# A change to a kernel

A Trainium2 kernel in Tile for eight cores. Each change is traced through the code before it is run; then its result is given, and at the end why.

## The inputs

From the reference program:

~~~python
D_MODEL = 1024
BATCH = 1
SEQ = 256
DEPTH = 2
CHUNK = 64
WINDOW = 128
WIN_CHUNKS = WINDOW // CHUNK
WIN_KEYS = WIN_CHUNKS * CHUNK
ATTN_WIDTH = D_MODEL // 2
POOL_WIDTH = D_MODEL - ATTN_WIDTH
HEAD_DIM = 64
N_Q_HEADS = ATTN_WIDTH // HEAD_DIM
N_KV_HEADS = 2
Q_PER_KV = N_Q_HEADS // N_KV_HEADS
KV_WIDTH = N_KV_HEADS * HEAD_DIM
POOL_WINDOWS = (2, 4, 8, 16)
N_POOL_GROUPS = len(POOL_WINDOWS)
POOL_GROUP_WIDTH = POOL_WIDTH // N_POOL_GROUPS
IN_WIDTH = ATTN_WIDTH + 2 * KV_WIDTH + POOL_WIDTH
D_FF = 2816
N_EXPERTS = 8
TOP_K = 2
N_DENSE = (DEPTH + 1) // 2
N_MOE = DEPTH // 2
RMS_EPS = 1e-6
kernel_name = "hybrid_swa_sink_pool_moe_sandwich"
_drawn_inputs = setup_float32
def setup_float32(seed: int = 0) -> dict:
    key = jax.random.key(0)
    ks = jax.random.split(key, 20)
    f = jnp.float32
    def nrm(k, shape, fan_in):
        return jax.random.normal(k, shape, f) * (fan_in ** -0.5)
    def gain(k, shape):
        return 1.0 + 0.1 * jax.random.normal(k, shape, f)
    return {
        "x": jax.random.normal(ks[0], (BATCH, SEQ, D_MODEL), f),
        "pre_mix_gain": gain(ks[1], (DEPTH, D_MODEL)),
        "w_in": nrm(ks[2], (DEPTH, D_MODEL, IN_WIDTH), D_MODEL),
        "attn_sinks": jax.random.normal(ks[3], (DEPTH, N_Q_HEADS), f),
        "pool_w": nrm(ks[4], (DEPTH, N_POOL_GROUPS, POOL_GROUP_WIDTH, POOL_GROUP_WIDTH), POOL_GROUP_WIDTH),
        "pool_scale": gain(ks[5], (DEPTH, POOL_WIDTH)),
        "attn_out_gain": gain(ks[6], (DEPTH, ATTN_WIDTH)),
        "pool_out_gain": gain(ks[7], (DEPTH, POOL_WIDTH)),
        "w_out": nrm(ks[8], (DEPTH, D_MODEL, D_MODEL), D_MODEL),
        "post_mix_gain": gain(ks[9], (DEPTH, D_MODEL)),
        "pre_ffn_gain": gain(ks[10], (DEPTH, D_MODEL)),
        "post_ffn_gain": gain(ks[11], (DEPTH, D_MODEL)),
        "dense_w_gate": nrm(ks[12], (N_DENSE, D_MODEL, D_FF), D_MODEL),
        "dense_w_up": nrm(ks[13], (N_DENSE, D_MODEL, D_FF), D_MODEL),
        "dense_w_down": nrm(ks[14], (N_DENSE, D_FF, D_MODEL), D_FF),
        "moe_router": nrm(ks[15], (N_MOE, D_MODEL, N_EXPERTS), D_MODEL),
        "moe_w_gate": nrm(ks[16], (N_MOE, N_EXPERTS, D_MODEL, D_FF), D_MODEL),
        "moe_w_up": nrm(ks[17], (N_MOE, N_EXPERTS, D_MODEL, D_FF), D_MODEL),
        "moe_w_down": nrm(ks[18], (N_MOE, N_EXPERTS, D_FF, D_MODEL), D_FF),
    }
def setup_float32(seed=0):
    import zlib
    import numpy as np
    out = dict(_drawn_inputs(seed))
    spreads = {}
    factors = {}
    for name, (base, spread) in spreads.items():
        noise = np.random.default_rng([zlib.crc32(name.encode()), seed]).standard_normal(out[name].shape)
        drawn = base * np.exp(spread * noise) if base else spread * noise
        out[name] = __import__('jax').numpy.asarray(drawn.astype(out[name].dtype))
    for name, factor in factors.items():
        out[name] = (out[name] * factor).astype(out[name].dtype)
    return out
def setup_inputs():
    return {k: jnp.asarray(v).astype(jnp.bfloat16) for k, v in setup_float32(0).items()}
~~~

## The kernel

This version passes the check below.

~~~python
import ml_dtypes
import numpy as np
from concourse import bass, mybir
BF = mybir.dt.bfloat16
F16 = mybir.dt.float16
F32 = mybir.dt.float32
ACT = mybir.ActivationFunctionType
ALU = mybir.AluOpType
AX = mybir.AxisListType
C8 = ("core_a", "core_b", "hbm")
G8 = [list(range(8))]
EPS = 1e-6
CAP = 128
CAP_LOW = 96
FF = 2816
ASC = 2.0**-6
def input_shard_spec():
    return {
        "pool_w": (None, ("core_a", "core_b"), None, "hbm"),
        "pool_scale": (None, C8),
        "attn_sinks": (None, C8),
        "dense_w_gate": (None, None, C8),
        "dense_w_up": (None, None, C8),
        "dense_w_down": (None, C8, None),
        "moe_w_gate": (None, C8, None, None),
        "moe_w_up": (None, C8, None, None),
        "moe_w_down": (None, C8, None, None),
    }
def _tables():
    p = np.arange(128)
    bias = np.full((8, 128, 512), -1e30, np.float32)
    for h in range(8):
        slope = 2.0 ** -(h + 1)
        for a, off in ((0, 0), (1, 256)):
            nk = 128 if a == 0 else 256
            t = a * 128 + p[:, None]
            s = np.arange(nk)[None, :]
            n = t // 64
            ok = (s // 64 == n) | (s // 64 == n - 1)
            bias[h, :, off : off + nk] = np.where(ok, -slope * np.abs(t - s), -1e30)
    pt = np.zeros((8, 128, 384), np.float32)
    for c in range(8):
        w = (2, 4, 8, 16)[c // 2]
        t = np.arange(256)
        cnt = np.minimum(t + 1, w)
        m = ((t[None, :] - t[:, None] >= 0) & (t[None, :] - t[:, None] < w)) / cnt[None, :]
        m = m - np.eye(256)
        pt[c, :, 0:256] = m[0:128, :]
        pt[c, :, 256:384] = m[128:256, 128:256]
    c16 = np.zeros((128, 128 + 64 + 128), np.float32)
    c16[:, 0:128] = np.eye(128)
    for a in range(2):
        for i in range(16):
            c16[p % 16 == i, 128 + a * 32 + a * 16 + i] = 1.0 / ASC
    c16[:, 192:] = np.arange(128)[None, :] - 512
    cb = np.zeros((128, 258), np.float32)
    cb[:, 0:2] = (p[:, None] // 64) == np.arange(2)[None, :]
    cb[:, 2:130] = (p[:, None] < p[None, :]) - 512.0 * np.eye(128)
    cb[:, 130:] = ((p[:, None] % 32) == (p[None, :] % 32)) / 1024.0
    return (
        bias.astype(ml_dtypes.bfloat16),
        pt.astype(np.float16),
        c16.astype(np.float16),
        cb.astype(ml_dtypes.bfloat16),
        (np.arange(4)[:, None] == p[None, :] // 32).astype(ml_dtypes.bfloat16),
    )
def kernel(tc, ins, outs):
    nc = tc.nc
    out = outs[0]
    tb_bias, tb_pt, tb_16, tb_b, tb_j = [nc.inline_tensor(t, name=f"tab{i}") for i, t in enumerate(_tables())]
    pid = nc.sync.partition_id()
    with tc.sbuf_pool(name="sb", bufs=1) as sb, tc.psum_pool(name="ps", bufs=1) as ps, tc.manual_schedule():
        def bank(k, name, dt=F32, cols=512):
            return ps.tile([128, cols], dt, name=name, tag=f"b{k}")
        nc.scalar.preload_act_table_set("natural_log_exp_and_others")
        zt = sb.tile([128, 512], BF, name="zt")
        nc.vector.memset(zt[:], 0.0)
        ones = sb.tile([128, 128], BF, name="ones")
        nc.gpsimd.memset(ones[:], 1.0)
        epst = sb.tile([128, 1], F32, name="epst")
        nc.vector.memset(epst[:], EPS)
        eps4 = sb.tile([128, 4], F32, name="eps4")
        nc.vector.memset(eps4[:, 0:3], 0.0)
        nc.vector.memset(eps4[:, 3:4], EPS)
        def after(dma, ins):
            tc.add_manual_dep(
                dma.ins, ins.ins.name, mybir.DependencyInfo(mybir.DependencyClass.Sync, mybir.DependencyReason.DATA), reason="pacing"
            )
        x0 = sb.tile([128, 2, 1024], BF, name="x0", tag="big", bufs=2)
        xsrc = ins["x"][0].rearrange("(a p) d -> p a d", p=128)
        nc.sync.dma_start(out=x0[:, 0], in_=xsrc[:, 0])
        nc.scalar.dma_start(out=x0[:, 1], in_=xsrc[:, 1])
        c16 = sb.tile([128, 320], F16, name="c16")
        nc.scalar.dma_start(out=c16[:], in_=tb_16[:, :])
        ident = c16[:, 0:128]
        iota = c16[:, 192:320]
        gr = sb.tile([24, 128], BF, name="gr")
        gpy = sb.tile([128, 24], F32, name="gpy")
        nc.scalar.dma_start(out=gr[0:8], in_=ins["pre_mix_gain"][0].rearrange("(k p) -> k p", p=128))
        nc.gpsimd.dma_start(out=gr[8:24, 0:64], in_=ins["attn_out_gain"].rearrange("l (r p) -> (l r) p", p=64))
        nc.gpsimd.dma_start(out=gr[8:24, 64:128], in_=ins["pool_out_gain"].rearrange("l (r p) -> (l r) p", p=64))
        def load_win(l):
            w = sb.tile([128, 8, 320], BF, name=f"win{l}", tag="win", bufs=2)
            src = ins["w_in"][l].rearrange("(k p) f -> p k f", p=128)
            nc.sync.dma_start(out=w[:, :, 0:64], in_=src[:, :, bass.ds(pid * 64, 64)])
            win.append(w)
            def rest():
                d = nc.sync.dma_start(out=w[:, :, 64:128], in_=src[:, :, bass.ds((pid // 4) * 64 + 512, 64)])
                nc.sync.dma_start(out=w[:, :, 128:192], in_=src[:, :, bass.ds((pid // 4) * 64 + 640, 64)])
                nc.sync.dma_start(out=w[:, :, 192:320], in_=src[:, :, bass.ds((pid // 2) * 128 + 768, 128)])
                return d
            return rest
        def load_wout(l):
            w = sb.tile([128, 8, 1024], BF, name=f"wout{l}", tag="wout")
            wout.append(w)
            src = ins["w_out"][l].rearrange("(b r p) f -> b p r f", b=2, p=64)
            def part(q0, q1):
                return [
                    nc.sync.dma_start(out=w[b * 64 : (b + 1) * 64, q * 2 : q * 2 + 2], in_=src[b, :, q * 2 : q * 2 + 2])
                    for q in range(8)
                    for b in range(2)
                    if q0 <= q * 2 + b < q1
                ][0]
            return part
        win, wout, wout_rest, win_rest = [], [], [], []
        load_win(0)()
        bias = sb.tile([128, 2, 256], BF, name="bias")
        nc.sync.dma_start(out=bias[:].rearrange("p a k -> p (a k)"), in_=tb_bias[bass.ds(pid, 1)].rearrange("o p f -> p (o f)"))
        pt = sb.tile([128, 384], F16, name="pt")
        nc.sync.dma_start(out=pt[:], in_=tb_pt[bass.ds(pid, 1)].rearrange("o p f -> p (o f)"))
        xo_b = sb.tile([128, 256], BF, name="xo_b")
        nc.sync.dma_start(out=xo_b[:], in_=ins["x"][0, bass.ds(pid * 32, 32)].rearrange("t (j c) -> j t c", j=4))
        c32 = sb.tile([128, 128], F32, name="c32")
        cb = sb.tile([128, 258], BF, name="cb")
        poolw = sb.tile([128, 2, 64], BF, name="poolw")
        psc = sb.tile([128, 2], F32, name="psc")
        snk = sb.tile([128, 2], F32, name="snk")
        wr = sb.tile([128, 8, 8], BF, name="wr")
        wr8 = sb.tile([8, 1024], BF, name="wr8", tag="act2")
        gL = {}
        with nc.allow_non_contiguous_dma(reason="small"):
            nc.gpsimd.dma_start(out=snk[:], in_=ins["attn_sinks"].rearrange("l o -> o l").broadcast_to([128, 2]))
            nc.gpsimd.dma_start(out=psc[64:128], in_=ins["pool_scale"].rearrange("l p -> p l"))
            nc.sync.dma_start(out=poolw[:], in_=ins["pool_w"].rearrange("l o p f -> p l (o f)"))
            nc.sync.dma_start(out=cb[:], in_=tb_b[:, :])
        indj = sb.tile([4, 128], BF, name="indj")
        nc.gpsimd.dma_start(out=indj[:], in_=tb_j[:, :])
        g4t = sb.tile([4, 4, 2, 256], BF, name="g4t", tag="mact")
        g4 = {}
        for i, key in enumerate(("post_mix_gain", "pre_ffn_gain", "post_ffn_gain", "pre_mix_gain")):
            g4[key] = g4t[:, i]
            nc.gpsimd.dma_start(out=g4[key], in_=ins[key].rearrange("l (j c) -> j l c", j=4))
        nc.gpsimd.tensor_copy(c32[:], cb[:, 130:258])
        def spread_gains(copy, k, *keys):
            pg = bank(k, f"pgain{keys[0][0]}{keys[0][1]}")
            g = sb.tile([128, len(keys), 256], BF, name=f"g_{keys[0][0]}{keys[0][1]}")
            for i, (key, l) in enumerate(keys):
                nc.tensor.matmul(pg[:, i * 256 : (i + 1) * 256], lhsT=indj[:], rhs=g4[key][:, l, :], start=True, stop=True)
                gL[key, l] = g[:, i, :]
            copy(g[:].rearrange("p i c -> p (i c)"), pg[:, 0 : len(keys) * 256])
        nc.gpsimd.dma_start(out=wr8[:], in_=ins["moe_router"][0].rearrange("(k p) e -> k (p e)", p=128))
        def spread_router(k):
            pw = bank(k, "pwr")
            for e in range(8):
                nc.tensor.matmul(
                    pw[:, e * 8 : (e + 1) * 8],
                    lhsT=wr8[:].rearrange("k (p e) -> k e p", e=8)[:, e],
                    rhs=ident[0:8, 0:8],
                    start=True,
                    stop=True,
                )
            nc.vector.tensor_copy(wr[:], pw[:, 0:64].rearrange("p (e k) -> p k e", e=8))
        wout0_part = load_wout(0)
        wout0_part(0, 7)
        dg = sb.tile([128, 8, 352], BF, name="dg", tag="dgu", bufs=2)
        du = sb.tile([128, 8, 352], BF, name="du", tag="dgu", bufs=2)
        dd = sb.tile([128, 3, 1024], BF, name="dd", tag="dd")
        def load_dense(ins_after):
            after(wout0_part(7, 8), ins_after)
            nc.sync.dma_start(out=dg[:], in_=ins["dense_w_gate"][0].rearrange("(k p) f -> p k f", p=128))
            nc.sync.dma_start(out=du[:], in_=ins["dense_w_up"][0].rearrange("(k p) f -> p k f", p=128))
            nc.sync.dma_start(out=dd[:, 0:2], in_=ins["dense_w_down"][0, 0:256].rearrange("(k p) f -> p k f", p=128))
            nc.sync.dma_start(out=dd[0:96, 2], in_=ins["dense_w_down"][0, 256:352])
            win_rest.append(load_win(1))
        CH = [(0, 6), (6, 12), (12, 18), (18, 22)]
        wg = sb.tile([128, 8, FF], BF, name="wg")
        wu = sb.tile([128, 8, FF], BF, name="wu")
        WD = [(0, 3, "wdp", 1), (3, 2, "dgu", 2), (5, 2, "dgu", 2), (7, 3, "dd", 1), (10, 2, "win", 2), (12, 2, "win", 2), (14, 8, "wout", 1)]
        wd, wtiles = {}, {}
        def moe_pieces():
            sg = ins["moe_w_gate"][0, 0].rearrange("(k p) f -> p k f", p=128)
            su = ins["moe_w_up"][0, 0].rearrange("(k p) f -> p k f", p=128)
            sd = ins["moe_w_down"][0, 0].rearrange("(k p) f -> p k f", p=128)
            for b, e in CH:
                f = slice(b * 128, e * 128)
                for w, src in ((wg, sg), (wu, su)):
                    for k in range(8):
                        yield nc.sync.dma_start(out=w[:, k, f], in_=src[:, k, f])
            for b, n, tag, nb in WD:
                w = sb.tile([128, n, 1024], BF, name=f"wd{b}", tag=tag, bufs=nb)
                wtiles[b] = w
                for i in range(n):
                    wd[b + i] = w[:, i]
            for c0, cn in RANGES:
                f = slice(c0, c0 + cn)
                for b, n, *_ in WD:
                    for i in range(0, n, 4):
                        e = min(n, i + 4)
                        yield nc.sync.dma_start(out=wtiles[b][:, i:e, f], in_=sd[:, b + i : b + e, f])
        pieces = moe_pieces()
        def prefetch(n, ins_after):
            for i in range(n):
                d = next(pieces, None)
                if d is not None and i == 0 and ins_after is not None:
                    after(d, ins_after)
        n_id = [0]
        def yg_of(l):
            return gpy[:, 8 + 8 * l : 16 + 8 * l]
        def t(shape, dt, tag):
            n_id[0] += 1
            return sb.tile(shape, dt, name=f"{tag}_{n_id[0]}", tag=tag)
        def bcast(dst, src, tag, **kw):
            with tc.collective(replica_groups=G8, shared_outs=[dst], sems=1) as cc:
                (r,) = cc.sems
                inc = cc.remote_dma_broadcast_einops(dst, src, remote_sem=r, **kw)
                cc.wait_inc(r, inc, acquire=[dst])
        def inv_sqrt(src, scale, shape, tag):
            ln = t(shape, F32, tag + "_ln")
            nc.scalar.activation(ln[:], src, ACT.Ln, scale=scale, bias=epst[:])
            r = t(shape, F32, tag)
            nc.scalar.activation(r[:], ln[:], ACT.Exp, scale=-0.5)
            return r
        def keep_warm(n, k):
            pw = bank(k, f"pw{n_id[0]}_{k}")
            n_id[0] += 1
            for _ in range(n):
                nc.tensor.matmul(pw[:], lhsT=zt[:, 0:128], rhs=zt[:], start=True, stop=True)
        def pad(n, k):
            pw = bank(k, f"pad{n_id[0]}_{k}")
            n_id[0] += 1
            for _ in range(n):
                nc.tensor.matmul(pw[:, 0:64], lhsT=zt[:, 0:128], rhs=zt[:, 0:64], start=True, stop=True)
        def sum_sq(x, st, c):
            sq = t([128, 256], BF, "junk")
            nc.scalar.activation(sq[:], x, ACT.Square, accum_out=st[:, c : c + 1])
        def new_stats():
            return t([128, 4], F32, "stats")
        def post_and_pre(x_old, st, f, f_act, key, l, key2, l2, spread):
            v = t([128, 256], F32, "v")
            nc.vector.tensor_tensor(v[:], f, gL[key, l], op=ALU.mult)
            sum_sq(f_act, st, 0)
            j2 = t([128, 256], BF, "junk2")
            nc.vector.scalar_tensor_tensor(j2[:], v[:], 2.0, x_old, op0=ALU.mult, op1=ALU.mult, accum_out=st[:, 1:2])
            sum_sq(v[:], st, 2)
            if spread:
                vg = sb.tile([128, 256], F32, name=f"vg{l}{key}", tag="mth", bufs=2)
                nc.vector.tensor_tensor(vg[:], v[:], gL[key2, l2], op=ALU.mult)
                xog = sb.tile([128, 256], F32, name=f"xog{l}{key}", tag="mth", bufs=2)
                nc.vector.tensor_tensor(xog[:], x_old, gL[key2, l2], op=ALU.mult)
            pss = bank(7, f"pss{n_id[0]}")
            nc.tensor.matmul(pss[:, 0:4], lhsT=c32[:, 0:128], rhs=st[:], start=True, stop=True)
            keep_warm(7 if spread else 8, 3)
            r = inv_sqrt(pss[:, 0:1], 1.0, [128, 1], "rstd")
            sc = t([128, 4], F32, "sc")
            nc.vector.tensor_tensor(sc[:], pss[:, 0:4], eps4[:], op=ALU.add)
            mid = t([128, 1], F32, "mid")
            nc.vector.scalar_tensor_tensor(mid[:], sc[:, 2:3], r[:, 0:1], sc[:, 1:2], op0=ALU.mult, op1=ALU.add)
            ln2 = t([128, 1], F32, "ln2")
            nc.scalar.activation(ln2[:], mid[:], ACT.Ln, scale=r[:, 0:1], bias=sc[:, 3:4])
            r2 = t([128, 1], F32, "rstd2")
            nc.scalar.activation(r2[:], ln2[:], ACT.Exp, scale=-0.5)
            xn = t([128, 256], F32, f"x{key}{l}")
            h = t([128, 256], F16, f"h{key2}{l2}")
            if spread:
                nc.vector.scalar_tensor_tensor(h[:], vg[:], r[:, 0:1], xog[:], op0=ALU.mult, op1=ALU.add)
                d2 = sb.tile([128, 128], F16, name=f"d2{l}{key}", tag="ye", bufs=3)
                nc.vector.tensor_scalar(d2[:], ident, r2[:, 0:1], None, op0=ALU.mult)
                return xn, (h, d2, lambda: nc.vector.scalar_tensor_tensor(xn[:], v[:], r[:, 0:1], x_old, op0=ALU.mult, op1=ALU.add))
            nc.vector.scalar_tensor_tensor(xn[:], v[:], r[:, 0:1], x_old, op0=ALU.mult, op1=ALU.add)
            nc.vector.scalar_tensor_tensor(h[:], xn[:], r2[:, 0:1], gL[key2, l2], op0=ALU.mult, op1=ALU.mult)
            return xn, h
        def send_T(h, tag, on_sent):
            hT = t([128, 2, 128], F16, f"hTo{tag}")
            h, d2, then = h if tag != "e" else (h, ident, lambda: None)
            pT = [bank(6 + c2, f"pT{tag}{c2}") for c2 in range(2)]
            for c2 in range(2):
                nc.tensor.matmul(pT[c2][:, 0:128], lhsT=h[:, c2 * 128 : (c2 + 1) * 128], rhs=d2[:] if tag != "e" else ident, start=True, stop=True)
            nc.vector.tensor_copy(hT[:, 0], pT[0][:, 0:128])
            then()
            on_sent(nc.scalar.copy(hT[:, 1], pT[1][:, 0:128]))
            if tag == "e":
                keep_warm(1, 3)
                return hT
            keep_warm(5 if tag == "f0" else 7, 3)
            hA = [sb.tile([128, 8, 128], F16, name=f"hA{tag}{c2}", tag="bigh", bufs=6) for c2 in range(2)]
            with tc.collective(replica_groups=G8, shared_outs=[hA[0][:], hA[1][:]], sems=2) as cc:
                incs = [
                    cc.remote_dma_broadcast_einops(hA[c2][:], hT[:, c2], remote_sem=cc.sems[c2], repeat="R p f -> S p R f")
                    for c2 in range(2)
                ]
                for c2 in range(2):
                    cc.wait_inc(cc.sems[c2], incs[c2], acquire=[hA[c2][:]])
            return hA
        KS = (0, 2, 4, 6, 1, 3, 5, 7)
        def mix(l, rhs, proj_vu, x_old, st, key2, l2):
            w = win[l]
            s2 = [bank((4, 6)[a], f"s{l}{a}") for a in range(2)]
            nc.vector.tensor_copy(bias[:, 0, 128:129], snk[:, l : l + 1])
            nc.vector.tensor_copy(bias[:, 1, 0:1], snk[:, l : l + 1])
            def add_bias():
                for a in range(2):
                    nk = 129 if a == 0 else 256
                    nc.tensor.matmul(s2[a][:, 0:nk], lhsT=ident, rhs=bias[:, a, 0:nk], start=True, stop=False)
            if l:
                add_bias()
            pq = bank(0, f"pq{l}")
            pk = bank(1, f"pk{l}")
            for k in KS:
                nc.tensor.matmul(pq[0:64, 0:256], lhsT=w[:, k, 0:64], rhs=rhs(k), start=(k == KS[0]), stop=(k == KS[-1]))
                nc.tensor.matmul(
                    pk[64:128, 0:256], lhsT=w[:, k, 64:128], rhs=rhs(k), start=(k == KS[0]), stop=(k == KS[-1]), tile_position=(0, 64)
                )
            if l == 0:
                add_bias()
            pvu = [bank(2 + a, f"pvu{l}{a}") for a in range(2)]
            proj_vu(pvu[0], w, 0, 0, 3)
            qT = t([64, 256], F16, "qT")
            kT = t([64, 256], F16, "kT")
            nc.scalar.activation(qT[:], pq[0:64, 0:256], ACT.Copy, scale=0.125)
            nc.vector.tensor_copy(kT[:], pk[64:128, 0:256])
            nc.tensor.matmul(s2[0][:, 0:128], lhsT=qT[:, 0:128], rhs=kT[:, 0:128], start=False, stop=True)
            nc.tensor.matmul(s2[1][:, 64:256], lhsT=qT[:, 128:256], rhs=kT[:, 64:256], start=False, stop=True)
            proj_vu(pvu[0], w, 0, 3, 8)
            proj_vu(pvu[1], w, 1, 0, 8)
            vu = t([128, 2, 192], F16, "vu")
            nm = t([128, 2], F32, "nm")
            for a in range(2):
                nk = 129 if a == 0 else 256
                nc.vector.reduce_max(nm[:, a : a + 1], s2[a][:, 0:nk], axis=AX.X, negate=True)
            e = t([128, 2, 256], F16, "e")
            den = t([128, 2], F32, "den")
            ri = t([128, 2], F32, "ri")
            pr = t([128, 2, 256], F16, "pr")
            for a in range(2):
                nk = 129 if a == 0 else 256
                nc.scalar.activation(e[:, a, 0:nk], s2[a][:, 0:nk], ACT.Exp, bias=nm[:, a : a + 1], accum_out=den[:, a : a + 1])
            nc.vector.tensor_copy(vu[:, 0], pvu[0][:, 0:192])
            nc.scalar.copy(vu[:, 1], pvu[1][:, 0:192])
            for a in range(2):
                nc.vector.reciprocal(ri[:, a : a + 1], den[:, a : a + 1])
                nk = 128 * (a + 1)
                nc.vector.tensor_scalar(pr[:, a, 0:nk], e[:, a, 0:nk], ri[:, a : a + 1], None, op0=ALU.mult)
            ppool = bank(5, f"ppool{l}")
            nc.tensor.matmul(ppool[:, 0:256], lhsT=vu[:, 0, 64:192], rhs=pt[:, 0:256], start=True, stop=False)
            nc.tensor.matmul(ppool[:, 128:256], lhsT=vu[:, 1, 64:192], rhs=pt[:, 256:384], start=False, stop=True)
            ppT = [bank(4, f"ppT{l}0", F16, 384), bank(7, f"ppT{l}1", F16, 384)]
            pT = t([128, 384], F16, "pT")
            nc.tensor.transpose(ppT[0][:, 0:128], pr[:, 0, 0:128], ident)
            for b in range(2):
                nc.tensor.transpose(ppT[1][:, b * 128 : (b + 1) * 128], pr[:, 1, b * 128 : (b + 1) * 128], ident)
            pooled = t([128, 256], F16, "pooled")
            nc.scalar.copy(pooled[:], ppool[:, 0:256])
            nc.vector.tensor_copy(pT[:, 0:128], ppT[0][:, 0:128])
            nc.vector.tensor_copy(pT[:, 128:384], ppT[1][:, 0:256])
            y = t([128, 8, 32], F16, "y")
            yv = y[:].rearrange("p s t -> p (s t)")
            pyp = bank(5, f"pyp{l}")
            nc.tensor.matmul(pyp[64:128, 0:256], lhsT=poolw[:, l, :], rhs=pooled[:], start=True, stop=True)
            sent = nc.scalar.activation(yv[64:128], pyp[64:128, 0:256], ACT.Copy, scale=psc[64:128, l : l + 1])
            if l == 0:
                sum_sq(x_old, st, 3)
            pya = bank(0, f"pya{l}")
            nc.tensor.matmul(pya[0:64, 0:128], lhsT=vu[:, 0, 0:64], rhs=pT[:, 0:128], start=True, stop=True)
            nc.tensor.matmul(pya[0:64, 128:256], lhsT=vu[64:128, 0, 0:64], rhs=pT[64:128, 128:256], start=True, stop=False)
            nc.tensor.matmul(pya[0:64, 128:256], lhsT=vu[:, 1, 0:64], rhs=pT[:, 256:384], start=False, stop=True)
            nc.vector.tensor_copy(yv[0:64], pya[0:64, 0:256])
            if l == 0:
                load_dense(sent)
                spread_gains(nc.vector.tensor_copy, 4, ("post_mix_gain", 0), ("pre_ffn_gain", 0))
                spread_gains(nc.scalar.copy, 6, ("post_ffn_gain", 0), ("pre_mix_gain", 1))
            else:
                prefetch(12, sent)
            keep_warm(7, 3)
            yr = t([128, 8, 32], F16, "yr")
            bcast(yr[:], y[:], f"y{l}", rearrange="R p S f -> S p R f")
            sq = t([128, 8, 32], BF, "ysq")
            nc.scalar.activation(sq[:], yr[:], ACT.Square)
            ygd = t([128, 8, 32], F16, "ygd")
            nc.vector.tensor_tensor(ygd[:], yr[:], yg_of(l).unsqueeze(2).broadcast_to([128, 8, 32]), op=ALU.mult)
            pss = bank(7, f"pyss{l}")
            for r in range(8):
                for j in range(4):
                    nc.tensor.matmul(
                        pss[j * 32 : (j + 1) * 32, 0:2],
                        lhsT=sq[:, r, :],
                        rhs=cb[:, 0:2],
                        start=(r == 0),
                        stop=(r == 7),
                        tile_position=(0, j * 32),
                    )
            po = [bank(1 + b, f"po{l}{b}") for b in range(2)]
            for r in range(8):
                for j in range(4):
                    for b in range(2):
                        nc.tensor.matmul(
                            po[b][j * 32 : (j + 1) * 32, 0:256],
                            lhsT=ygd[b * 64 : (b + 1) * 64, r, :],
                            rhs=wout[l][b * 64 : (b + 1) * 64, r, j * 256 : (j + 1) * 256],
                            start=(r == 0),
                            stop=(r == 7),
                            tile_position=(b * 64, j * 32),
                        )
            rs = inv_sqrt(pss[:, 0:2], 1.0 / 512, [128, 2], "yrs")
            f = t([128, 256], F32, "f")
            nc.scalar.activation(f[:], po[0][:, 0:256], ACT.Copy, scale=rs[:, 0:1])
            f2 = t([128, 256], F32, "f2")
            nc.vector.scalar_tensor_tensor(f2[:], po[1][:, 0:256], rs[:, 1:2], f[:], op0=ALU.mult, op1=ALU.add)
            keep_warm(5, 3)
            return post_and_pre(x_old, st, f2[:], f2[:], "post_mix_gain", l, key2, l2, l == 0)
        RANGES = ((0, 512), (512, 256), (768, 256))
        def exchange_sum(emit, tag, pfs):
            rv = [sb.tile([128, 2, n], F16, name=f"rv{tag}{q}", tag="bigh", bufs=6) for q, (_, n) in enumerate(RANGES)]
            with tc.collective(replica_groups=G8, shared_outs=[r[:] for r in rv], sems=3) as cc:
                incs = []
                for q in range(3):
                    part = emit(q)
                    incs.append(
                        cc.remote_dma_broadcast_einops(
                            rv[q][:], part[:], remote_sem=cc.sems[q], rearrange="R (S i) a f -> S (R i) a f"
                        )
                    )
                for q in range(3):
                    cc.wait_inc(cc.sems[q], incs[q], acquire=[rv[q][:]])
            for q, (c0, n) in enumerate(RANGES):
                for a in range(2):
                    for j in range(n // 256):
                        jj = c0 // 256 + j
                        for pf in pfs:
                            nc.tensor.matmul(
                                pf[jj * 32 : (jj + 1) * 32, 0:256],
                                lhsT=c16[:, 128 + a * 32 : 160 + a * 32],
                                rhs=rv[q][:, a, j * 256 : (j + 1) * 256],
                                start=(a == 0),
                                stop=(a == 1),
                                tile_position=(0, jj * 32),
                            )
            return [pf[:, 0:256] for pf in pfs]
        ss0 = sb.tile([128, 2, 2], F32, name="ss0")
        ssum = sb.tile([128, 2], F32, name="ssum")
        hT0 = sb.tile([128, 8, 256], F16, name="hT0", tag="big", bufs=2)
        dr = sb.tile([128, 2, 128], F16, name="dr")
        for a in range(2):
            h0 = sb.tile([128, 2, 512], BF, name=f"h0{a}", tag="bigh", bufs=6)
            nc.scalar.activation(h0[:, 0], x0[:, a, 0:512], ACT.Square, accum_out=ss0[:, a, 0:1])
            nc.vector.scalar_tensor_tensor(
                h0[:, 1], x0[:, a, 512:1024], 1.0, x0[:, a, 512:1024], op0=ALU.mult, op1=ALU.mult, accum_out=ss0[:, a, 1:2]
            )
            nc.vector.tensor_tensor(ssum[:, a : a + 1], ss0[:, a, 0:1], ss0[:, a, 1:2], op=ALU.add)
        rs0 = [inv_sqrt(ssum[:, a : a + 1], 1.0 / 1024, [128, 1], f"rs0{a}") for a in range(2)]
        keep_warm(9, 6)
        pgr = bank(7, "pgr")
        nc.tensor.matmul(pgr[:, 0:24], lhsT=gr[:], rhs=ident[0:24, 0:24], start=True, stop=True)
        for a in range(2):
            nc.vector.tensor_scalar(dr[:, a], ident, rs0[a][:, 0:1], None, op0=ALU.mult)
        nc.vector.tensor_copy(gpy[:], pgr[:, 0:24])
        keep_warm(3, 6)
        for a in range(2):
            for b in range(2):
                pt0 = bank(a * 2 + b, f"pt0{a}{b}")
                for k in range(4):
                    nc.tensor.matmul(
                        pt0[:, k * 128 : (k + 1) * 128],
                        lhsT=x0[:, a, (b * 4 + k) * 128 : (b * 4 + k + 1) * 128],
                        rhs=dr[:, a],
                        start=True,
                        stop=True,
                    )
                nv = 4 if b == 0 else 2 * a
                if nv:
                    nc.vector.tensor_tensor(
                        hT0[:, b * 4 : b * 4 + nv, a * 128 : (a + 1) * 128],
                        pt0[:, 0 : nv * 128].rearrange("p (k f) -> p k f", k=nv),
                        gpy[:, b * 4 : b * 4 + nv].unsqueeze(2).broadcast_to([128, nv, 128]),
                        op=ALU.mult,
                    )
                if b == 1:
                    for k in range(nv, 4):
                        nc.scalar.activation(
                            hT0[:, 4 + k, a * 128 : (a + 1) * 128],
                            pt0[:, k * 128 : (k + 1) * 128],
                            ACT.Copy,
                            scale=gpy[:, 4 + k : 5 + k],
                        )
        def proj_vu0(pvu, w, a, k0, k1):
            for k in range(k0, k1):
                nc.tensor.matmul(
                    pvu[:, 0:192], lhsT=hT0[:, k, a * 128 : (a + 1) * 128], rhs=w[:, k, 128:320], start=(k == 0), stop=(k == 7)
                )
        st = new_stats()
        x1, h = mix(0, lambda k: hT0[:, k, :], proj_vu0, xo_b[:], st, "pre_ffn_gain", 0)
        def after_hf(i):
            after(win_rest[0](), i)
            spread_gains(nc.vector.tensor_copy, 1, ("post_mix_gain", 1), ("pre_ffn_gain", 1))
            spread_gains(nc.vector.tensor_copy, 2, ("post_ffn_gain", 1))
            wout_rest.append(load_wout(1))
            wout_rest[0](0, 7)
            prefetch(1, None)
        hF = send_T(h, "f0", after_hf)
        st = new_stats()
        sum_sq(x1[:], st, 3)
        def nat(hA, k):
            j, c2 = k // 2, k % 2
            return hA[c2][:, :, j * 32 : (j + 1) * 32]
        nc.scalar.preload_act_table_set("silu_and_others")
        actT = sb.tile([128, 3, 256], F16, name="dact")
        pgu = [bank(3 + m, f"pgu{m}") for m in range(3)]
        def dense_gu(m, z, ks):
            n = 128 if m < 2 else 96
            for k in ks:
                nc.tensor.matmul(
                    pgu[m][0:n, z * 256 : (z + 1) * 256],
                    lhsT=(dg, du)[z][:, k, m * 128 : m * 128 + n],
                    rhs=nat(hF, k),
                    start=(k == KS[0]),
                    stop=(k == KS[-1]),
                )
        for m in range(3):
            dense_gu(m, 0, KS[0:4])
        for m in range(3):
            n = 128 if m < 2 else 96
            dense_gu(m, 0, KS[4:8])
            dense_gu(m, 1, KS)
            th = t([128, 256], F32, "th")
            nc.scalar.activation(th[0:n], pgu[m][0:n, 0:256], ACT.Silu)
            for a in range(2):
                nc.vector.scalar_tensor_tensor(
                    actT[0:n, m, a * 128 : (a + 1) * 128].rearrange("p (r i) -> p r i", r=8),
                    th[0:n].rearrange("p (r b i) -> p b r i", r=8, b=2)[:, a],
                    ASC,
                    pgu[m][0:n, 256:512].rearrange("p (r b i) -> p b r i", r=8, b=2)[:, a],
                    op0=ALU.mult,
                    op1=ALU.mult,
                )
        def dense_part(q):
            c0, cn = RANGES[q]
            part = sb.tile([128, 2, cn], F16, name=f"part0{q}", tag="bigh", bufs=6)
            pd = [bank((0, 6, 0)[q] + a, f"pd{a}{q}") for a in range(2)]
            for ms in ((0, 1), (2,)):
                for a in range(2):
                    for m in ms:
                        n = 128 if m < 2 else 96
                        last = nc.tensor.matmul(
                            pd[a][:, 0:cn],
                            lhsT=actT[0:n, m, a * 128 : (a + 1) * 128],
                            rhs=dd[0:n, m, c0 : c0 + cn],
                            start=(m == 0),
                            stop=(m == 2),
                        )
            nc.vector.tensor_copy(part[:, 0], pd[0][:, 0:cn])
            nc.scalar.copy(part[:, 1], pd[1][:, 0:cn])
            if q == 2:
                nc.scalar.preload_act_table_set("natural_log_exp_and_others")
                after(wout_rest[0](7, 8), last)
                prefetch(7, None)
                keep_warm(3, 3)
                spread_router(5)
            return part
        f, f_act = exchange_sum(dense_part, "0", [bank(2, "pf0"), bank(4, "pf0b")])
        keep_warm(4, 3)
        x2, h = post_and_pre(x1[:], st, f, f_act, "post_ffn_gain", 0, "pre_mix_gain", 1, True)
        hM = send_T(h, "m1", lambda i: prefetch(10, i))
        st = new_stats()
        sum_sq(x2[:], st, 3)
        def proj_vu1(pvu, w, a, k0, k1):
            for k in KS[k0:k1]:
                j, c2 = k // 2, k % 2
                for r in range(4):
                    nc.tensor.matmul(
                        pvu[r * 32 : (r + 1) * 32, 0:192],
                        lhsT=hM[c2][:, a * 4 + r, j * 32 : (j + 1) * 32],
                        rhs=w[:, k, 128:320],
                        start=(k == KS[0]),
                        stop=(k == KS[-1]),
                        tile_position=(0, r * 32),
                    )
        x3, h = mix(1, lambda k: nat(hM, k), proj_vu1, x2[:], st, "pre_ffn_gain", 1)
        hTo = send_T(h, "e", lambda i: None)
        hall = sb.tile([128, 2, 1024], F16, name="hall", tag="big", bufs=2)
        mk = sb.tile([128, 2], BF, name="mk")
        ge = sb.tile([128, 2], F32, name="ge")
        with tc.collective(replica_groups=G8, shared_outs=[hall[:], mk[:], ge[:]], sems=3) as cc:
            inc0 = 0
            for j in range(4):
                inc0 += cc.remote_dma_broadcast_einops(
                    hall[:, :, j * 256 : (j + 1) * 256],
                    h[j * 32 : (j + 1) * 32, :],
                    remote_sem=cc.sems[0],
                    repeat="R (a i) c -> S (R i) a c",
                    sizes={"a": 2},
                )
            pl = bank(7, "pl")
            for k in range(8):
                j, c2 = k // 2, k % 2
                nc.tensor.matmul(pl[0:32, 0:8], lhsT=hTo[:, c2, j * 32 : (j + 1) * 32], rhs=wr[:, k, :], start=(k == 0), stop=(k == 7))
            keep_warm(5, 6)
            mx = sb.tile([32, 8], F32, name="mx")
            lg = pl[0:32, 0:8]
            got_lg = nc.vector.max(mx[:], lg)
            mkt = sb.tile([32, 8], BF, name="mkt")
            nc.vector.tensor_scalar(mkt[:], lg, mx[:, 1:2], None, op0=ALU.is_ge)
            prefetch(200, got_lg)
            rr = {"rearrange": "R (a i) S -> S (R i) a", "sizes": {"a": 2}}
            inc1 = cc.remote_dma_broadcast_einops(mk[:], mkt[:], remote_sem=cc.sems[1], **rr)
            nmx = sb.tile([32, 1], F32, name="nmx")
            nc.vector.tensor_scalar(nmx[:], mx[:, 0:1], -1.0, None, op0=ALU.mult)
            ex = sb.tile([32, 8], F32, name="ex")
            nc.scalar.activation(ex[:], lg, ACT.Exp, bias=nmx[:])
            nc.scalar.preload_act_table_set("silu_and_others")
            gm = sb.tile([32, 8], F32, name="gm")
            dn = sb.tile([32, 1], F32, name="dn")
            nc.vector.scalar_tensor_tensor(gm[:], lg, mx[:, 1:2], ex[:], op0=ALU.is_ge, op1=ALU.mult, accum_out=dn[:])
            rdn = sb.tile([32, 1], F32, name="rdn")
            nc.vector.reciprocal(rdn[:], dn[:])
            gt = sb.tile([32, 8], F32, name="gt")
            nc.vector.tensor_scalar(gt[:], gm[:], rdn[:, 0:1], None, op0=ALU.mult)
            inc2 = cc.remote_dma_broadcast_einops(ge[:], gt[:], remote_sem=cc.sems[2], **rr)
            cc.wait_inc(cc.sems[1], inc1, acquire=[mk[:]])
            cc.wait_inc(cc.sems[0], inc0, acquire=[hall[:]])
            cc.wait_inc(cc.sems[2], inc2, acquire=[ge[:]])
        pqs = {}
        def open_pq(k, qa):
            b = bank(k, f"pq{k}")
            c = 0
            for q, a in qa:
                n = RANGES[q][1]
                pqs[q, a] = b[:, c : c + n]
                c += n
            nc.tensor.matmul(b[:, 0:c], lhsT=zt[:, 0:128], rhs=zt[:, 0:c], start=True, stop=False)
        open_pq(0, ((0, 0),))
        open_pq(1, ((0, 1),))
        open_pq(2, ((1, 0), (1, 1)))
        open_pq(3, ((2, 0),))
        pos = bank(7, "ppos")
        nc.tensor.matmul(pos[:, 0:2], lhsT=cb[:, 2:130], rhs=mk[:], start=True, stop=False)
        nc.tensor.matmul(pos[:, 1:2], lhsT=ones[:], rhs=mk[:, 0:1], start=False, stop=True)
        for a in range(2):
            nc.tensor.matmul(pos[:, 2:3], lhsT=ones[:], rhs=mk[:, a : a + 1], start=(a == 0), stop=(a == 1))
        sel = sb.tile([128, 2, CAP], F16, name="sel")
        selg = sb.tile([128, 2, CAP], F16, name="selg")
        for a in range(2):
            nc.vector.tensor_scalar(sel[:, a], iota[:, 0:CAP], pos[:, a : a + 1], None, op0=ALU.is_equal)
        cnt = sb.tile([128, 1], mybir.dt.int32, name="cnt")
        nc.vector.tensor_copy(cnt[:], pos[:, 2:3])
        hg = sb.tile([128, 8, CAP], F16, name="hg", tag="big", bufs=2)
        pgs = []
        for b in range(2):
            pg = bank(4 + b, f"pg{b}")
            for k in range(4):
                for a in range(2):
                    nc.tensor.matmul(
                        pg[:, k * CAP : (k + 1) * CAP],
                        lhsT=hall[:, a, (b * 4 + k) * 128 : (b * 4 + k + 1) * 128],
                        rhs=sel[:, a],
                        start=(a == 0),
                        stop=(a == 1),
                    )
            pgs.append(pg)
        n_slots = nc.values_load(
            cnt[0:1, 0:1], min_val=0, max_val=256, skip_runtime_bounds_check_because="a count over 256 tokens"
        )
        for b in range(2):
            (nc.scalar.copy if b else nc.vector.tensor_copy)(
                hg[:, b * 4 : b * 4 + 4].rearrange("p k c -> p (k c)"), pgs[b][:, 0 : 4 * CAP]
            )
        keep_warm(4, 6)
        for a in range(2):
            nc.vector.tensor_scalar(
                selg[:, a], iota[:, 0:CAP], pos[:, a : a + 1], ge[:, a : a + 1], op0=ALU.is_equal, op1=ALU.mult
            )
        posb = sb.tile([128, 2], F32, name="posb")
        nc.vector.tensor_scalar(posb[:], pos[:, 0:2], float(CAP), None, op0=ALU.subtract)
        sT = sb.tile([128, 2, 128], F16, name="sT")
        act = sb.tile([128, 22, CAP], F16, name="mact", tag="mact")
        nc.gpsimd.memset(act[:, :, CAP_LOW:CAP], 0.0)
        def gate_up(cap):
            for gi in range(11):
                pgu = bank(4 + gi % 3, f"pgu{gi}m{cap}")
                for z, ww in ((0, wg), (1, wu)):
                    for q in range(2):
                        o = (gi * 2 + q) * 128
                        for k in range(8):
                            nc.tensor.matmul(
                                pgu[:, (z * 2 + q) * cap : (z * 2 + q + 1) * cap],
                                lhsT=ww[:, k, o : o + 128],
                                rhs=hg[:, k, 0:cap],
                                start=(k == 0),
                                stop=(k == 7),
                            )
                if gi == 0:
                    psT = bank(6, "psT", F16, 256)
                    for a in range(2):
                        nc.tensor.transpose(psT[0:CAP, a * 128 : (a + 1) * 128], selg[:, a], ident)
                    nc.vector.tensor_copy(sT[0:CAP].rearrange("p a c -> p (a c)"), psT[0:CAP, 0:256])
                n = 2 * cap
                th = sb.tile([128, n], F32, name=f"mth{gi}_{cap}", tag="mth", bufs=2)
                nc.scalar.activation(th[:], pgu[:, 0:n], ACT.Silu)
                nc.vector.scalar_tensor_tensor(
                    act[:, gi * 2 : gi * 2 + 2, 0:cap],
                    th[:].rearrange("p (m c) -> p m c", m=2),
                    ASC,
                    pgu[:, n : 2 * n].rearrange("p (m c) -> p m c", m=2),
                    op0=ALU.mult,
                    op1=ALU.mult,
                )
        pys, yes = {}, {}
        def down(q, m0, m1):
            c0, cn = RANGES[q]
            for m in range(m0, m1):
                nc.tensor.matmul(
                    pys[q][0:CAP, 0:cn], lhsT=act[:, m], rhs=wd[m][:, c0 : c0 + cn], start=(m == 0), stop=(m == 21)
                )
        def evac(q):
            cn = RANGES[q][1]
            yes[q] = sb.tile([128, cn], F16, name=f"ye{q}", tag="ye", bufs=3)
            nc.vector.tensor_copy(yes[q][0:CAP], pys[q][0:CAP, 0:cn])
        pys[0] = bank(7, "py0")
        with tc.If(n_slots <= CAP_LOW) as cmp:
            gate_up(CAP_LOW)
            down(0, 0, 3)
            keep_warm(8, 6)
        with cmp.Else():
            gate_up(CAP)
            down(0, 0, 3)
            keep_warm(8, 6)
        down(0, 3, 22)
        def overflow_and_down1():
            with tc.If(n_slots > CAP):
                sel2 = sb.tile([128, 2, 128], F16, name="sel2")
                hg2 = sb.tile([128, 8, 128], F16, name="hg2", tag="bigh", bufs=6)
                sT2 = sb.tile([128, 2, 128], F16, name="sT2")
                for a in range(2):
                    nc.vector.tensor_scalar(sel2[:, a], iota, posb[:, a : a + 1], None, op0=ALU.is_equal)
                for h in range(2):
                    pg = bank(5, f"pg2{h}")
                    for k in range(4):
                        for a in range(2):
                            nc.tensor.matmul(
                                pg[:, k * 128 : (k + 1) * 128],
                                lhsT=hall[:, a, (h * 4 + k) * 128 : (h * 4 + k + 1) * 128],
                                rhs=sel2[:, a],
                                start=(a == 0),
                                stop=(a == 1),
                            )
                    nc.vector.tensor_copy(hg2[:, h * 4 : h * 4 + 4].rearrange("p k c -> p (k c)"), pg[:])
                for a in range(2):
                    nc.vector.tensor_scalar(
                        sel2[:, a], iota, posb[:, a : a + 1], ge[:, a : a + 1], op0=ALU.is_equal, op1=ALU.mult
                    )
                psT2 = bank(5, "psT2", F16, 256)
                for a in range(2):
                    nc.tensor.transpose(psT2[:, a * 128 : (a + 1) * 128], sel2[:, a], ident)
                nc.vector.tensor_copy(sT2[:].rearrange("p a c -> p (a c)"), psT2[:, 0:256])
                act2 = sb.tile([128, 22, 128], F16, name="act2", tag="act2")
                with tc.For_i(0, 22) as i:
                    pgu2 = bank(5, "pgu2")
                    for z, ww in ((0, wg), (1, wu)):
                        for k in range(8):
                            nc.tensor.matmul(
                                pgu2[:, z * 128 : (z + 1) * 128],
                                lhsT=ww[:, k, bass.ds(i * 128, 128)],
                                rhs=hg2[:, k],
                                start=(k == 0),
                                stop=(k == 7),
                            )
                    sg2 = t([128, 128], F32, "sg2")
                    nc.scalar.activation(sg2[:], pgu2[:, 0:128], ACT.Silu)
                    nc.vector.scalar_tensor_tensor(
                        act2[:, bass.ds(i, 1)].rearrange("p o c -> p (o c)"), sg2[:], ASC, pgu2[:, 128:256], op0=ALU.mult, op1=ALU.mult
                    )
                ye2 = sb.tile([128, 1024], F16, name="ye2", tag="bigh", bufs=6)
                for hf in range(2):
                    py2 = bank(5, f"py2{hf}")
                    for m in range(22):
                        nc.tensor.matmul(
                            py2[:], lhsT=act2[:, m], rhs=wd[m][:, hf * 512 : (hf + 1) * 512], start=(m == 0), stop=(m == 21)
                        )
                    nc.vector.tensor_copy(ye2[:, hf * 512 : (hf + 1) * 512], py2[:])
                for q, (c0, cn) in enumerate(RANGES):
                    for a in range(2):
                        nc.tensor.matmul(pqs[q, a], lhsT=sT2[:, a], rhs=ye2[:, c0 : c0 + cn], start=False, stop=False)
            down(1, 0, 22)
        def moe_part(q):
            cn = RANGES[q][1]
            if q == 0:
                pys[1] = bank(4, "py1")
                overflow_and_down1()
                evac(0)
                evac(1)
            elif q == 1:
                pys[2] = bank(5, "py2")
                down(2, 0, 4)
            else:
                down(2, 4, 22)
                evac(2)
            part = sb.tile([128, 2, cn], F16, name=f"part1{q}", tag="bigh", bufs=6)
            for a in range(2):
                nc.tensor.matmul(pqs[q, a], lhsT=sT[0:CAP, a], rhs=yes[q][0:CAP, :], start=False, stop=(q != 1 or a == 1))
            for a in range(2):
                if a:
                    nc.scalar.copy(part[:, a], pqs[q, a])
                else:
                    nc.vector.tensor_copy(part[:, a], pqs[q, a])
            if q == 2:
                nc.scalar.preload_act_table_set("natural_log_exp_and_others")
            return part
        open_pq(6, ((2, 1),))
        (f,) = exchange_sum(moe_part, "1", [bank(0, "pf1")])
        st = new_stats()
        sum_sq(f, st, 0)
        v = t([128, 256], F32, "v")
        nc.vector.tensor_tensor(v[:], f, gL["post_ffn_gain", 1], op=ALU.mult)
        pss = bank(7, "pssz")
        nc.tensor.matmul(pss[:, 0:1], lhsT=c32[:, 0:128], rhs=st[:, 0:1], start=True, stop=True)
        r = inv_sqrt(pss[:, 0:1], 1.0, [128, 1], "rstd")
        x4 = sb.tile([128, 256], BF, name="x4")
        nc.vector.scalar_tensor_tensor(x4[:], v[:], r[:, 0:1], x3[:], op0=ALU.mult, op1=ALU.add)
        ob = [sb.tile([128, 2, 512], BF, name=f"ob{hf}", tag="bigh", bufs=6) for hf in range(2)]
        with tc.collective(replica_groups=G8, shared_outs=[o[:] for o in ob], sems=2) as cc:
            incs = [0, 0]
            for j in range(4):
                incs[j // 2] += cc.remote_dma_broadcast_einops(
                    ob[j // 2][:, :, (j % 2) * 256 : (j % 2 + 1) * 256],
                    x4[j * 32 : (j + 1) * 32, :],
                    remote_sem=cc.sems[j // 2],
                    repeat="R (i a) c -> S (R i) a c",
                    sizes={"a": 2},
                )
            for hf in range(2):
                cc.wait_inc(cc.sems[hf], incs[hf], acquire=[ob[hf][:]])
        ov = out[0].rearrange("(p a) d -> p a d", a=2)
        for hf in range(2):
            (nc.scalar, nc.sync)[hf].dma_start(out=ov[:, :, hf * 512 : (hf + 1) * 512], in_=ob[hf][:])
~~~

## The check

Each version is built for the chip and then run in the instruction-level simulator with its race detector on. The run must end, and the outputs must be finite and agree with the reference within bounds. A version can fail by a data race, a semaphore race, a deadlock, NaN or inf, wrong values, a read of memory that it has not written, or a refusal by the build. The simulator fills memory that was never written with NaN and refuses most reads of bytes that still belong to an earlier tile. Tile gives a tile its slot at its first write; tiles of one tag take their slots in the order in which the code first writes them, while other ready work may be reordered; a deadlock over slots is found when the kernel is built.

## Change 1, to the kernel above

~~~diff
--- before.py
+++ after.py
@@ -28,10 +28,10 @@
     }
 def _tables():
     p = np.arange(128)
-    bias = np.full((8, 128, 512), -1e30, np.float32)
+    bias = np.full((8, 128, 385), -1e30, np.float32)
     for h in range(8):
         slope = 2.0 ** -(h + 1)
-        for a, off in ((0, 0), (1, 256)):
+        for a, off in ((0, 0), (1, 129)):
             nk = 128 if a == 0 else 256
             t = a * 128 + p[:, None]
             s = np.arange(nk)[None, :]
@@ -91,7 +91,7 @@
         nc.sync.dma_start(out=x0[:, 0], in_=xsrc[:, 0])
         nc.scalar.dma_start(out=x0[:, 1], in_=xsrc[:, 1])
         c16 = sb.tile([128, 320], F16, name="c16")
-        nc.scalar.dma_start(out=c16[:], in_=tb_16[:, :])
+        nc.scalar.dma_start(out=c16[:, 0:128], in_=tb_16[:, 0:128])
         ident = c16[:, 0:128]
         iota = c16[:, 192:320]
         gr = sb.tile([24, 128], BF, name="gr")
@@ -124,12 +124,10 @@
             return part
         win, wout, wout_rest, win_rest = [], [], [], []
         load_win(0)()
-        bias = sb.tile([128, 2, 256], BF, name="bias")
-        nc.sync.dma_start(out=bias[:].rearrange("p a k -> p (a k)"), in_=tb_bias[bass.ds(pid, 1)].rearrange("o p f -> p (o f)"))
+        bias = sb.tile([128, 385], BF, name="bias")
+        nc.sync.dma_start(out=bias[:], in_=tb_bias[bass.ds(pid, 1)].rearrange("o p f -> p (o f)"))
         pt = sb.tile([128, 384], F16, name="pt")
         nc.sync.dma_start(out=pt[:], in_=tb_pt[bass.ds(pid, 1)].rearrange("o p f -> p (o f)"))
-        xo_b = sb.tile([128, 256], BF, name="xo_b")
-        nc.sync.dma_start(out=xo_b[:], in_=ins["x"][0, bass.ds(pid * 32, 32)].rearrange("t (j c) -> j t c", j=4))
         c32 = sb.tile([128, 128], F32, name="c32")
         cb = sb.tile([128, 258], BF, name="cb")
         poolw = sb.tile([128, 2, 64], BF, name="poolw")
@@ -171,12 +169,15 @@
                 )
             nc.vector.tensor_copy(wr[:], pw[:, 0:64].rearrange("p (e k) -> p k e", e=8))
         wout0_part = load_wout(0)
+        xo_b = sb.tile([128, 256], BF, name="xo_b")
         wout0_part(0, 7)
         dg = sb.tile([128, 8, 352], BF, name="dg", tag="dgu", bufs=2)
         du = sb.tile([128, 8, 352], BF, name="du", tag="dgu", bufs=2)
         dd = sb.tile([128, 3, 1024], BF, name="dd", tag="dd")
         def load_dense(ins_after):
             after(wout0_part(7, 8), ins_after)
+            nc.sync.dma_start(out=xo_b[:], in_=ins["x"][0, bass.ds(pid * 32, 32)].rearrange("t (j c) -> j t c", j=4))
+            nc.sync.dma_start(out=c16[:, 128:320], in_=tb_16[:, 128:320])
             nc.sync.dma_start(out=dg[:], in_=ins["dense_w_gate"][0].rearrange("(k p) f -> p k f", p=128))
             nc.sync.dma_start(out=du[:], in_=ins["dense_w_up"][0].rearrange("(k p) f -> p k f", p=128))
             nc.sync.dma_start(out=dd[:, 0:2], in_=ins["dense_w_down"][0, 0:256].rearrange("(k p) f -> p k f", p=128))
@@ -305,12 +306,11 @@
         def mix(l, rhs, proj_vu, x_old, st, key2, l2):
             w = win[l]
             s2 = [bank((4, 6)[a], f"s{l}{a}") for a in range(2)]
-            nc.vector.tensor_copy(bias[:, 0, 128:129], snk[:, l : l + 1])
-            nc.vector.tensor_copy(bias[:, 1, 0:1], snk[:, l : l + 1])
+            nc.vector.tensor_copy(bias[:, 128:130], snk[:, l : l + 1].broadcast_to([128, 2]))
             def add_bias():
                 for a in range(2):
                     nk = 129 if a == 0 else 256
-                    nc.tensor.matmul(s2[a][:, 0:nk], lhsT=ident, rhs=bias[:, a, 0:nk], start=True, stop=False)
+                    nc.tensor.matmul(s2[a][:, 0:nk], lhsT=ident, rhs=bias[:, a * 129 : a * 129 + nk], start=True, stop=False)
             if l:
                 add_bias()
             pq = bank(0, f"pq{l}")
~~~

### Trace

1. The hunks, in order.
- `_tables`: the bias table goes from 512 to 385 columns, and the second block's offset from 256 to 129.
- `c16`: the early scalar-queue DMA now fills only columns 0:128.
- `bias`: the tile becomes `[128, 385]`, loaded by one flat DMA. The early `xo_b` tile and its DMA are removed.
- After `load_wout(0)`: `xo_b = sb.tile([128, 256], BF, name="xo_b")` is created with no DMA. Inside `load_dense`, two sync DMAs are added, one for `xo_b` and one for `c16[:, 128:320]`.
- `mix`: two sink copies become one copy into `bias[:, 128:130]`, and the bias matmul's rhs becomes `bias[:, a * 129 : a * 129 + nk]`.

No PSUM bank, semaphore count or shared pool tag changes. `bias`, `c16` and `xo_b` each keep a tag of their own.

2. Bias table layout. For `a=0`, `off=0` and `nk=128`, so columns 0..127 are filled. For `a=1`, `off=129` and `nk=256`, so columns 129..384 are filled. The last index is 384 in a width of 385, so it fits. Column 128 keeps -1e30 from `np.full`. The DMA source `tb_bias[bass.ds(pid, 1)].rearrange("o p f -> p (o f)")` is 128 by 385, matching the tile. The shapes agree.

3. The matmul slices. With `a=0`, `nk=129` and the rhs is columns 0:129, which is 128 scores plus column 128. With `a=1`, `nk=256` and the rhs is columns 129:385. The output widths `s2[a][:, 0:nk]` are 129 and 256, equal to the rhs widths and within one 512-column bank. Is an odd start legal? Column 129 of bf16 is byte 258, a multiple of 2. The Trainium skill's SBUF page asks only that an operand start at a multiple of its element size, so the operand is legal.

4. The sink columns. Before, the sink went to `bias[:, 0, 128:129]` and `bias[:, 1, 0:1]`. In the new layout these are 0+128 = 128 and 129+0 = 129. `nc.vector.tensor_copy(bias[:, 128:130], snk[:, l : l + 1].broadcast_to([128, 2]))` writes exactly 128 and 129. The source is `[128,1]` expanded to `[128,2]` with a zero step, fp32 to bf16, both in SBUF. For `a=1`, key 0 is outside the window of tokens 128..255: n is 2 or 3, and s//64 = 0 is neither n nor n-1. That column is therefore free to carry the sink, and the score matmul writes only `s2[1][:, 64:256]`. For `a=0`, the score matmul writes `0:128` and leaves column 128 to the sink. The values are the same as before.

5. Ordering on `bias`. For `l=0`, the DMA writes the whole tile, the vector copy overwrites two columns, and the matmuls in `add_bias` read it. For `l=1`, the copy rewrites the same two columns after the first layer's matmuls read them. These are tracked write-after-write, read-after-write and write-after-read pairs on one tile, all in program order. There is no race.

6. `c16`. Who reads columns 128:320 before `load_dense`? Every early use goes through `ident = c16[:, 0:128]`: the `pgr` matmul with `ident[0:24, 0:24]`, the `dr` scaling, `add_bias`, and the transposes in `mix`. The wider readers are `lhsT=c16[:, 128 + a * 32 : 160 + a * 32]` in `exchange_sum` and `iota` in the expert selection. Both are written after `mix(0, ...)` returns, hence after the DMA in `load_dense`. The two DMAs cover 0:128 and 128:320 without a gap. Each read has a writer before it.

7. `xo_b`. Its only DMA now stands in `load_dense`. Which readers come before that call? `mix` is called as `mix(0, ..., xo_b[:], st, "pre_ffn_gain", 0)`, so `x_old` is `xo_b[:]`. The body runs in this order:
- `sent = nc.scalar.activation(yv[64:128], ...)`
- `if l == 0:` followed by `sum_sq(x_old, st, 3)`
- the `pya` matmuls and `nc.vector.tensor_copy(yv[0:64], ...)`
- `if l == 0:` followed by `load_dense(sent)`

So `sum_sq` comes first. It issues `nc.scalar.activation(sq[:], x, ACT.Square, accum_out=st[:, c : c + 1])` with `x = xo_b[:]`, reading all 128 partitions by 256 columns. At that point no instruction has written `xo_b`.

8. Could some other write fill `xo_b` earlier? The name occurs at the tile creation, the DMA in `load_dense`, and the `mix` argument. The removed DMA was the only early writer. The diff has no hunk that moves `sum_sq`, and its last hunk ends at `add_bias()` and `pq`. There is no earlier writer.

9. Could scheduling place the DMA ahead of the read? The dependency is derived from trace order. A read traced before a write gives the DMA a write-after-read edge behind the activation, which is the reverse of what is needed. The block is also under `tc.manual_schedule()`. Moreover, `after(wout0_part(7, 8), ins_after)` makes the preceding sync DMA wait on `sent`, and the `xo_b` DMA sits behind it on the same queue. The read therefore meets unwritten bytes on every schedule.

10. The consequence if it runs on. NaN in `xo_b` puts NaN in `st[:, 3]`. This goes through the `pss` matmul to `sc[:, 3:4]`, then as a bias to `ln2` and `r2`, and then to `d2` and `hF`. Later readers of `xo_b` in `post_and_pre` (`j2`, `xog`, `xn`) follow the DMA and would see good data, but the statistic is already spoiled.

11. Is there a cycle instead? The DMA waits on the activation's read and on `sent`, and neither waits on the DMA. A tile that takes its slot at its first write is here read before having one. Whether the builder objects at that point is not shown in the printed lines.

12. Weighing. The bias repacking and the split `c16` load hold up. The one fault is certain: `sum_sq(x_old, st, 3)` reads `xo_b` before `load_dense` issues its only write. The forecast is a failure as a read of never-written memory. NaN propagation or a refusal by the build are the less likely ways for the same fault to be reported.

Verdict before the run: it reads memory that it has not written, or goes out of bounds (chance of passing: 3 in 100).

### Result

The version read memory that it had not written, or went out of bounds.

~~~text
concourse.bass_interp.WorkerFailure: Worker process crashed during simulation: 1 (exit code 1), 2 (exit code 1), 3 (exit code 1), 4 (exit code 1), 5 (exit code 1), 6 (exit code 1), 7 (exit code 1), 8 (exit code 1)
Worker 1 raised RuntimeError: Attempt to read data for sbuf tensor xo_b_154 (id: 27) accessed memory that's uninitialized
(The other workers' errors are in this exception's `raised`, and on stderr.)
~~~

## Trying a fix

Step 7 found it: the message's `xo_b_154` is the tile that `sum_sq(x_old, st, 3)` squares before `load_dense(sent)` issues its only DMA. The read must follow that call. Moving the read, not the DMA, keeps the deferred load; `st[:, 3]` is first needed in `post_and_pre`.

~~~diff
--- before.py
+++ after.py
@@ -368,6 +368,4 @@
             nc.tensor.matmul(pyp[64:128, 0:256], lhsT=poolw[:, l, :], rhs=pooled[:], start=True, stop=True)
             sent = nc.scalar.activation(yv[64:128], pyp[64:128, 0:256], ACT.Copy, scale=psc[64:128, l : l + 1])
-            if l == 0:
-                sum_sq(x_old, st, 3)
             pya = bank(0, f"pya{l}")
             nc.tensor.matmul(pya[0:64, 0:128], lhsT=vu[:, 0, 0:64], rhs=pT[:, 0:128], start=True, stop=True)
@@ -386,4 +384,6 @@
             sq = t([128, 8, 32], BF, "ysq")
             nc.scalar.activation(sq[:], yr[:], ACT.Square)
+            if l == 0:
+                sum_sq(x_old, st, 3)
             ygd = t([128, 8, 32], F16, "ygd")
             nc.vector.tensor_tensor(ygd[:], yr[:], yg_of(l).unsqueeze(2).broadcast_to([128, 8, 32]), op=ALU.mult)
~~~

The square is now traced after the `xo_b` DMA, so it waits for that load, while the DMA waits only for `sent`; no cycle forms. `st[:, 3]` is still written before the `pss` matmul reads `st`, and `junk` still has its first write here. The remaining risk is a second fault hidden by the first, in the packed `bias` or split `c16`, whose ranges and writers match. A pass is likely. Chance of passing: 91 in 100.

The patched version passed the check.

The run confirms that the read of `xo_b` now has its load before it, though the patched version was not run on a chip. The patch cures the fault and keeps the deferred load. It gives up squaring `x_old` before the exchange of `y`. By the code, a place right after `load_dense(sent)` would also do (not run). "the DMA waits only for `sent`" is loose: that wait is on the `wout` DMA ahead of it in the sync queue.

## Why change 1 failed

Most reads need an earlier write of the same bytes, as this one does; this comes from the check's description and the message. Before the change, the `xo_b` DMA was traced ahead of `mix`, so the Square activation depended on it. On a chip, by the code, the sum in `st[:, 3]` would take whatever SBUF held and spoil `r2` and `d2`, so the results on a chip would be wrong as well (not run).

The trace in hindsight. Steps 7, 8 and 9 decided it, and they hold. Step 11 left open whether the builder would object; the result settles that, since the error came during simulation, with the program built. The patched version keeps the 385-column `bias`, the joint sink copy into `bias[:, 128:130]`, the split `c16` load and the late `xo_b` load, and passes, which supports steps 2 to 6 as far as the check reaches. Step 10's spread of NaN was not run, because the read itself stopped the simulation.

To carry over. When a load is moved into a helper that is called partway through a function, list every reader of that tile, including those that reach it under a parameter name, and check that none is traced before the call, unless another write of the bytes it reads comes first.
